# A change to a kernel

A Trainium2 kernel in raw Bass. Each change is traced through the code before it is run; then its result is given, and at the end why.

## The inputs

From the reference program:

~~~python
D_MODEL = 1024
BATCH = 1
SEQ = 256
DEPTH = 2
N_MIXERS = 2
N_MLA_LAYERS = (DEPTH + 1) // 2
N_DIL_LAYERS = DEPTH // 2
MLA_HEADS = 16
MLA_NOPE = 64
MLA_ROPE = 32
MLA_QK = MLA_NOPE + MLA_ROPE
MLA_V = 64
Q_LORA = 3 * D_MODEL // 8
KV_LORA = D_MODEL // 4
MLA_IN = Q_LORA + KV_LORA + MLA_ROPE
ROPE_THETA = 10000.0
Q_BLOCK = 128
DIL_GROUPS = ((128, 1), (512, 4), (2048, 16))
N_DIL_GROUPS = len(DIL_GROUPS)
DIL_HEADS = 16
DIL_HEAD_DIM = 64
DIL_IN = N_DIL_GROUPS * 3 * DIL_HEADS * DIL_HEAD_DIM
N_BUCKETS = 32
MAX_DISTANCE = 1024
D_FF = 4 * D_MODEL
N_MOD = 6
EPS = 1e-6
DEPTH_2 = 1
CHUNK = 64
MIX_WIDTH = D_MODEL
LRU_WIDTH = MIX_WIDTH // 2
LRU_BLOCKS = 8
LRU_BLOCK = LRU_WIDTH // LRU_BLOCKS
CONV_WIDTH = 4
LRU_C = 8.0
ATT_WIDTH = MIX_WIDTH - LRU_WIDTH
ATT_HEADS = 8
ATT_HEAD_DIM = ATT_WIDTH // ATT_HEADS
LEFT_CHUNKS = 8
BAND_CHUNKS = LEFT_CHUNKS + 1
REL_CLIP = 128
MEM_LEN = 256
MEM_HEADS = 4
MEM_HEAD_DIM = D_MODEL // MEM_HEADS
PEER_HEADS = 8
N_KEYS = 128
def setup_inputs(seed=0):
    out = dict(first_inputs(seed))
    for name, value in second_inputs(seed + 1).items():
        if name != "x":
            out[name + "_2"] = value
    return out
def setup_inputs(seed=0):
    import zlib
    import numpy as np
    out = dict(_drawn_inputs(seed))
    spreads = {}
    factors = {'norm_mix': 4.784,
     'mla_g_qa': 8.0,
     'mla_g_kva': 3.97,
     'mla_g_q': 8.0,
     'mla_g_k': 8.0,
     'dil_g_q': 8.0,
     'dil_g_k': 8.0,
     'rel_bias': 2.779,
     'conv_b_2': 2.688,
     'gate_a_b_2': 8.0,
     'gate_x_b_2': 8.0,
     'norm_grp_a_2': 3.547,
     'norm_grp_b_2': 3.643,
     'norm_cross_2': 8.0,
     'norm_mem_2': 8.0,
     'norm_ffn_2': 23.756,
     'norm_final_2': 7.937}
    for name, (base, spread) in spreads.items():
        noise = np.random.default_rng([zlib.crc32(name.encode()), seed]).standard_normal(out[name].shape)
        drawn = base * np.exp(spread * noise) if base else spread * noise
        out[name] = jnp.asarray(drawn.astype(out[name].dtype))
    for name, factor in factors.items():
        out[name] = (out[name] * factor).astype(out[name].dtype)
    return out
~~~

## The kernel

This version passes the check below. Parts that the changes do not touch are left out, as marked.

~~~python
from collections import deque
from contextlib import ExitStack
from itertools import chain
import numpy as np
import concourse.bass as bass
from concourse import mybir
ALU = mybir.AluOpType
ACT = mybir.ActivationFunctionType
F32 = mybir.dt.float32
I32 = mybir.dt.int32
U32 = mybir.dt.uint32
AX = mybir.AxisListType
# ... lines 13 to 44 left out
    def wait_ge(self, sem, value):
        if value > self.known.get(id(sem), 0):
            self.known[id(sem)] = value
            self.e.wait_ge(sem, value)
# ... lines 49 to 57 left out
PE_ADA = (0, 1, 3, 5)
# ... lines 59 to 88 left out
    beside = {3: ("conv", 0), 4: ("conv", 1), 5: ("conv", 2), 6: ("conv", 3), 8: ("gates", 0), 9: ("lam", 0),
              10: ("decay", 0), 12: ("scan", 0)}
# ... lines 91 to 145 left out
    quads, sums, gathered, last = 0, [], 0, -9
# ... lines 147 to 151 left out
        sums = []
# ... lines 153 to 224 left out
PLAN = []
def plan():
    out = []
    def add(name, n, cols=1024, first=0):
        out.extend((name, first + i, cols) for i in range(n))
    add("mla_w_in", 8, 672)
    for kind, i in MLA_ORDER:
# ... lines 232 to 239 left out
    for kind, i, j in DIL_ORDER:
        if kind in ("dil_v", "dil_qk", "dil_w_o"):
# ... lines 242 to 244 left out
    for kind, name, blk in MIX_ORDER + CROSS_ORDER:
# ... lines 246 to 251 left out
PLAN = plan()
UNIT_OF = {(name, blk): u for u, (name, blk, _) in enumerate(PLAN)}
AHEAD = NSPLIT - 1
def buffers(nc, ctx):
    b = Bufs()
    count = [0]
    def sb(name, cols, dt=F32, where=ctx):
        count[0] += 1
        return where.enter_context(nc.sbuf_tensor(f"{name}_{count[0]}", [128, cols], dt))[:]
    def pair(name, cols, where):
        return [sb(name + "h", cols, F32R, where), sb(name + "l", cols, F32R, where)]
    b.xT = sb("xT", 2048)
    b.xs3 = b.xT.rearrange("p (k t) -> p k t", k=8)
# ... lines 265 to 269 left out
    b.mod = sb("mod", 96)
    b.col = sb("col", 64)
    b.lt = b.col[:, 32:60].rearrange("p (z n) -> p z n", z=7)
    b.psum = ctx.enter_context(nc.psum_tensor("psum", [128, 8, 512], F32))
# ... lines 274 to 279 left out
    m.hh = pair("mla_h", 2048, s)
# ... lines 281 to 317 left out
    m.ring = m.na[:, 0:1024]
    s.close()
    b.mlp = []
    for layer in range(2):
        s = ExitStack()
        m = Bufs()
        m.hh = pair("mlp_h", 2048, s)
        m.sq = sb("mlp_sq", 2048, where=s)
        m.tmp = sb("mlp_tmp", 768, where=s)
        m.h1 = pair("h1", 8192, s)
        m.rbf = sb("rb", 1024, where=s)
# ... lines 329 to 334 left out
    m.hh = pair("dil_h", 2048, s)
    m.qk = sb("qk", 2 * 6 * 256, where=s).rearrange("p (b z t) -> p b z t", b=2, z=6)
    with ExitStack() as values:
        m.vtf = sb("vt", 8 * 768, where=values)
# ... lines 339 to 341 left out
    m.work = sb("work", 2048, where=s)
    m.st = sb("dst", 64, where=s).rearrange("p (t s h) -> p t s h", t=2, s=2)
# ... lines 344 to 348 left out
        m.key = sb("key", 64, where=early)
# ... lines 350 to 352 left out
    sq = [sb("head_squares", 512, where=s) for _ in range(3)]
    m.hsq, m.hrq = [sq[0], sq[2], sq[2]], [sq[1], sq[0], sq[1]]
    s.close()
# ... lines 356 to 369 stand in the diff
    m.B2f = sb("B2", 4096, where=s)
    m.B2 = m.B2f.rearrange("p (h t n) -> p h t n", h=8, t=2)
    m.xp = sb("xp", 1040, where=s).rearrange("p (c t) -> p c t", c=4)
    for name in ("ge", "q2", "k2", "xc", "ra", "ia", "La"):
# ... lines 374 to 386 left out
        else:
# ... lines 388 to 393 stand in the diff
    m.y = pair("y", 2048, s)
# ... lines 395 to 397 left out
    m.hh = pair("cross_h", 2048, s)
    m.sq = sb("cross_sq", 2048, where=s)
    m.tmp = sb("cross_tmp", 768, where=s)
    m.ring = sb("cross_ring", 1024, where=s)
    m.qM = sb("qM", 2048, where=s).rearrange("p (k t) -> p k t", k=8)
    m.work = sb("cross_work", 3072, where=s)
# ... lines 404 to 411 left out
    m.sq, m.skTf, m.tmp = tail[0][:, 0:2048], tail[1][:, 0:2048], tail[4][:, 0:768]
# ... lines 413 to 451 left out
def vc(b, name, i, n=1):
    a, m = VEC[name]
    return b.vec[:, a + i:a + i + n]
def sp(pair, k, n=256, a=0, w=None):
    return [x[:, k * n + a:k * n + a + (n - a if w is None else w)] for x in pair]
# ... lines 457 to 460 left out
def tensor_program(e, b, S, at):
# ... lines 462 to 464 left out
    ident, ones, blk = cc(b, "ident"), cc(b, "ones"), cc(b, "blk")
    def take(*name):
        i, sem, key = free.popleft()
        if sem is not None:
            pe.wait_ge(sem, at[key])
        at[("bank",) + name] = i
        return b.psum[:, i, :]
    def give(*name, sem, key):
        free.append((at[("bank",) + name], sem, key))
    def mm(o, l, r, start, stop, mark=None, loose=False):
        i = e.matmul(o, l, r, start=start, stop=stop, skip_group_check=loose)
        if mark:
            i.then_inc(S.pe, 1)
            n[0] += 1
            at[mark] = n[0]
    def mm3(o, l, r, start, stop, unit=False, loose=False):
        e.matmul(o, l[0], r[0], start=start, stop=False, skip_group_check=loose)
        e.matmul(o, l[0], r[1], start=False, stop=False, skip_group_check=loose)
        i = e.matmul(o, l[1], r[0], start=False, stop=stop, skip_group_check=loose)
        if unit:
            i.then_inc(S.unit, 1)
    def tr(o, i, mark=None):
# ... lines 487 to 491 left out
    def weights(name, blk_):
        u = UNIT_OF[name, blk_]
        pe.wait_ge(S.lo, u + 1)
        return u % NSPLIT
    def wsp(j, a, m):
        return [b.wh[j][:, a:a + m], b.wl[j][:, a:a + m]]
    def phase(name):
        at["phase", "pe", name] = n[0]
    def opening(tag, name, src, src_at, out_sem, first=0):
        ps = take(tag, 0)
# ... lines 502 to 508 left out
        give(tag, 0, sem=out_sem, key=(tag, "out", 0))
    def project(tag, name, m, src, src_at, out_sem, first=0, after=None):
        for c in range(m // 128):
            if not after and c < 2:
                if c == 0:
                    opening(tag, name, src, src_at, out_sem, first)
                continue
            if c % 2 == 0:
                ps = take(tag, c // 2)
            j = weights(name, first + c)
            for k in range(8):
                if c == 0:
                    sem, key = src_at(k)
                    pe.wait_ge(sem, at[key])
                z = (c % 2) * 256
                mm3(ps[:, z:z + 256], wsp(j, k * 128, 128), sp(src, k), k == 0, k == 7, unit=k == 7)
            if c % 2:
                give(tag, c // 2, sem=out_sem, key=(tag, "out", c // 2))
            if after:
                after(c)
    def tok_units(tag, name, first, src, src_at, width, out_sem):
        ps = take(tag)
# ... lines 531 to 539 left out
        give(tag, sem=out_sem, key=(tag, "out"))
    def to_feature(tag, src3, nk, width, out_sem, src_at):
        for c0 in range(0, nk, 2):
            m = min(2, nk - c0)
            ps = take(tag, c0)
            sem, key = src_at
# ... lines 546 to 552 left out
    def norm_sums(tag, nk, sq):
        q3 = sq.rearrange("p (k t) -> p k t", k=nk)
        ps = take(tag, "sum")
# ... lines 556 to 558 left out
        give(tag, "sum", sem=S.act, key=(tag, "ms"))
    def square_sums(tag, c2, ring):
        if c2 == 0:
            take(tag, "total")
        ps = b.psum[:, at["bank", tag, "total"], :]
        pe.wait_ge(S.act, at[tag, "square", c2])
        r = ring[:, (c2 % 2) * 512:(c2 % 2) * 512 + 512]
        for j in range(2):
            mm(ps[:, 0:256], ones, r[:, j * 256:j * 256 + 256], c2 == 0 and j == 0, c2 == 3 and j == 1,
# ... lines 568 to 581 stand in the diff
        if c % 2 == 0:
            take(tag, c // 2)
        ps = b.psum[:, at["bank", tag, c // 2], :]
        j = weights(name, c)
        for k in range(8):
            sem, key = src_at(k)
            pe.wait_ge(sem, at[key])
            z = (c % 2) * 256
            mm3(ps[:, z:z + 256], wsp(j, k * 128, 128), sp(src, k), k == 0, k == 7, unit=k == 7)
        if c % 2:
            give(tag, c // 2, sem=out_sem, key=(tag, "out", c // 2))
    def token_unit(tag, name, c, src, src_at, out_sem):
        c2, h = c // 2, c % 2
        if h == 0:
            take(tag, c2)
        ps = b.psum[:, at["bank", tag, c2], :]
        j = weights(name, c)
        for t in range(2):
            for k in range(4):
                sem, key = src_at(4 * h + k)
# ... lines 602 to 606 left out
    def rows_unit(tag, name, k, x, first, last):
# ... lines 608 to 611 left out
        for c in range(8):
            o = b.psum[:, at["bank", tag, c // 2], (c % 2) * 256:(c % 2) * 256 + 256]
            w, done = wsp(j, c * 128, 128), last and c % 2 == 1
# ... lines 615 to 665 left out
    def mla():
# ... lines 667 to 684 left out
        def turn_row(o, i, mark=None):
# ... lines 686 to 782 left out
            give("mod col", g, sem=S.dve, key=("mod", "out", g))
# ... lines 784 to 824 left out
        ps = take("n0", "sum")
# ... lines 826 to 847 left out
        for kind, i in MLA_ORDER:
# ... lines 849 to 858 left out
            elif kind == "modrow":
                give("mod", i, sem=S.act, key=("mod", "row", i))
# ... lines 861 to 874 left out
        for c2 in range(4):
            square_sums("mla_o", c2, m.ring)
    def mlp(layer, norm):
# ... lines 878 to 898 stand in the diff
        yield
# ... lines 900 to 923 left out
    def dilated():
# ... lines 925 to 987 left out
        def rows(i):
# ... lines 989 to 993 left out
            for c in range(8):
                o = b.psum[:, at["bank", "dil_o", c // 2], (c % 2) * 256:(c % 2) * 256 + 256]
                w, x = wsp(j, c * 128, 128), m.o[:, i]
                first, last = i == 0 and c % 2 == 0, i == 7 and c % 2 == 1
# ... lines 998 to 1004 left out
        for kind, i, z in DIL_ORDER:
# ... lines 1006 to 1027 left out
        for c2 in range(4):
            give("dil_o", c2, sem=S.dve, key=("dil_o", "out", c2))
            square_sums("dil_o", c2, m.work)
    def mixer2():
        m = b.mix
        phase("mix")
        def memory():
            yield
            yield
            yield
# ... lines 1038 to 1044 stand in the diff
                ps = take("gate", c)
                pe.wait_ge(S.dve, at["conv", c])
                pe.wait_ge(S.gates, 16)
                mm(ps[:, 0:256], m.gw[:, c, :], m.xc[:, c, :], True, True)
                mm(ps[:, 256:512], m.gw[:, 4 + c, :], m.xc[:, c, :], True, True, mark=("gates", c))
# ... lines 1050 to 1056 stand in the diff
            r0 = (h % 2) * 64
            for t in range(2):
                mm(ps[:, t * 256:t * 256 + 256], m.q2[r0:r0 + 64, h // 2, t * 128:t * 128 + 128],
                   m.k2[r0:r0 + 64, h // 2, :], True, True, mark=mark if t else None)
        work = m.work.rearrange("p (z b n) -> p z b n", z=2, b=3)
        step = attention_steps("chunk", 8, scores, lambda h, kb: m.v2[:, kb, h * 64:h * 64 + 64], 64, work[:, 1],
                               work[:, 0], S.act)
        side = memory()
        squares = {"ya": m.xcf, "yb": m.work[:, 0:1024]}
# ... lines 1066 to 1072 stand in the diff
                    feature_unit("mk", name, i, m.memT, mem_at, S.act)
                elif name == "w_mem_v":
                    token_unit("mv", name, i, m.memT, mem_at, S.act)
                else:
                    pe.wait_ge(S.dve, at["ya" if i < 4 else "yb", "lo", i % 4])
# ... lines 1078 to 1086 left out
    def cross():
# ... lines 1088 to 1090 left out
        src_at = lambda k: (S.pool if k % 2 else S.dve, ("n5", "lo", k))
        def scores(h, ps, mark):
            pe.wait_ge(S.act, at["mq", "out", h])
# ... lines 1094 to 1101 left out
        work = m.work.rearrange("p (z b n) -> p z b n", z=2, b=3)
        step = attention_steps("mem", 4, scores, values, 256, work[:, 1], work[:, 0], S.dve)
        for kind, name, i in CROSS_ORDER:
# ... lines 1105 to 1116 left out
        for c2 in range(4):
            square_sums("mo", c2, m.ring)
    def peer():
        m = b.peer
        phase("peer")
        src_at = lambda k: (S.pool if k % 2 else S.dve, ("n6", "lo", k))
        for kind, i, x in PEER_ORDER:
# ... lines 1124 to 1160 left out
        acc = [[take("acc", t, h) for h in range(2)] for t in range(2)]
# ... lines 1162 to 1180 left out
def scalar_program(e, b, S, at, d):
    ac = Engine(e)
    n = [0]
    nhi = [0]
    eps = cc(b, "eps")
    def act(o, i, f, mark=None, **kw):
        e.activation(o, i, f, **kw).then_inc(S.act, 1)
        n[0] += 1
        if mark:
            at[mark] = n[0]
        return n[0]
# ... lines 1192 to 1198 left out
    def unit(name, blk):
        u = UNIT_OF[name, blk]
        ahead(u)
        return u
    def bank(*name):
        return b.psum[:, at[("bank",) + name], :]
# ... lines 1205 to 1209 left out
    def rsqrt(tag, src, scale, x, y):
        act(x, src, ACT.Identity, scale=scale, bias=eps, mark=(tag, "ms"))
        ac.wait_ge(S.act, n[0])
        act(y, x, ACT.Abs_reciprocal_sqrt, mark=(tag, "rs0"))
# ... lines 1214 to 1220 left out
    def norm_high(tag, nk, dst, sq):
        for k in range(nk):
            z = slice(k * 256, k * 256 + 256)
            ac.wait_ge(S.dve, at[tag, "scaled", k])
            act(dst[0][:, z], sq[:, z], ACT.Copy, mark=(tag, "hi", k))
    def square(tag, c2, ring, after):
        ac.wait_ge(S.dve, at[after])
        if c2 >= 2:
            ac.wait_ge(S.pe, at[tag, "squares", c2 - 2])
        r = ring[:, (c2 % 2) * 512:(c2 % 2) * 512 + 512]
# ... lines 1231 to 1243 stand in the diff
            z = slice(k * 256, k * 256 + 256)
            ac.wait_ge(S.dve, at[tag, "scaled", k])
            if shift is None:
# ... lines 1247 to 1257 stand in the diff
    def attention_steps(tag, nh, scale, biased, sbuf, ptb, st, per, out):
        def step(i):
            if i < nh:
                src = sbuf[:, i % 3, :] if biased else bank(tag, "s", i)
# ... lines 1262 to 1273 left out
    def mla():
# ... lines 1275 to 1281 left out
        act(m.ccol, m.ccol, ACT.Silu, mark="c col")
# ... lines 1283 to 1285 left out
        act(b.cond, b.cond, ACT.Silu, mark=("cond",))
        ac.wait_ge(S.dve, at["angles"])
        act(m.trig, m.trig, ACT.Sin, mark=("trig",))
# ... lines 1289 to 1391 left out
        for kind, i in MLA_ORDER:
# ... lines 1393 to 1402 left out
            elif kind in ("qT", "kT"):
                ac.wait_ge(S.pe, at[kind, "turned", i])
                act((m.qT if kind == "qT" else m.kT)[0:96, i:i + 2, :],
                    bank(kind, i)[0:96].rearrange("p (c t) -> p c t", c=2), ACT.Copy,
                    scale=vc(b, "g_q" if kind == "qT" else "g_k", 0)[0:96, :], mark=(kind, "out", i))
            elif kind == "modrow":
                ac.wait_ge(S.pe, at["mod", 4 * i + 3])
                ac.wait_ge(S.pe, at["mod", "col", i - 2] if i >= 2 else at["ada", "col", PE_ADA[-1]])
# ... lines 1411 to 1420 left out
        for c2 in range(4):
            square("mla_o", c2, m.ring, ("mla_o", "out", c2))
    def mlp(layer, norm, sums):
        m, tag = b.mlp[layer], f"mlp{layer}"
        phase(tag)
        _, shift = shift_gain(b, layer, 3)
        norm_x(norm, sums, shift, m.hh, m.sq, m.tmp)
        for c in range(32):
            u = unit("mlp_w1", 32 * layer + c)
            if c % 2:
                c2 = c // 2
                r = m.rb[:, c2 % 2, :]
                ac.wait_ge(S.unit, u + 1)
                if c2 >= 2:
                    ac.wait_ge(S.dve, at[(tag, 1), "h1", c2 - 2])
# ... lines 1436 to 1450 stand in the diff
        def step(i):
# ... lines 1452 to 1486 left out
        for kind, i, z in DIL_ORDER:
# ... lines 1488 to 1525 left out
            elif kind == "root square":
                ac.wait_ge(S.act, at["root", i, z])
# ... lines 1528 to 1536 left out
        for c2 in range(4):
            square("dil_o", c2, m.work, ("dil_o", "out", c2))
# ... lines 1539 to 1545 stand in the diff
                ac.wait_ge(S.act, n[0])
                act(m.iaf, m.mt[:, t, :], ACT.Square, scale=1.0 / 32, accum_out=m.sm[:, t:t + 1])
# ... lines 1548 to 1553 left out
            for c in range(0, 8, 2):
                ac.wait_ge(S.pe, at[("memT", c), "turned", 0])
                for k in range(2):
                    act(m.memT[0][:, (c + k) * 256:(c + k) * 256 + 256],
                        bank(("memT", c), 0)[:, k * 256:k * 256 + 256], ACT.Copy, scale=vc(b, "memn", c + k),
                        mark=(("memT", c), "hi"))
                yield
# ... lines 1561 to 1572 stand in the diff
            ac.wait_ge(S.pe, at[mark])
            act(m.at[:, c2 * 512:c2 * 512 + 512], bank("chunk", "o", c2), ACT.Copy, mark=("chunk", "out", c2))
        work = m.work.rearrange("p (z b n) -> p z b n", z=2, b=3)
        step = attention_steps("chunk", 8, 1.0, True, work[:, 0], work[:, 1], m.st, 4, attended)
        side = memory()
        src = {"ya": m.Laf, "yb": m.at}
        sq = {"ya": m.xcf, "yb": m.work[:, 0:1024]}
# ... lines 1580 to 1591 stand in the diff
                        mark=("mk", "out", i // 2))
# ... lines 1593 to 1623 left out
        for c2 in range(4):
# ... lines 1625 to 1629 left out
    def cross():
        m, x = b.cross, b.mix
        phase("cross")
        work = m.work.rearrange("p (z b n) -> p z b n", z=2, b=3)
        step = attention_steps("mem", 4, 1.0 / 16, False, work[:, 0], work[:, 1], m.st, 1,
                               lambda c2, mark: split_out("mem", c2, x.memT, mark))
        for kind, name, i in CROSS_ORDER:
# ... lines 1637 to 1648 left out
        for c2 in range(4):
# ... lines 1650 to 1656 left out
        for kind, i, x in PEER_ORDER:
# ... lines 1658 to 1727 left out
def vector_program(e, b, S, at):
    ve = Engine(e)
    n = [0]
    nlo = [0]
    def op(i, mark=None):
# ... lines 1733 to 1737 left out
    def own():
        ve.wait_ge(S.dve, n[0])
    def tt(o, x, y, f, mark=None):
        return op(e.tensor_tensor(o, x, y, f), mark)
# ... lines 1742 to 1745 left out
    def stt(o, x, s, y, f0, f1, mark=None):
        return op(e.scalar_tensor_tensor(out=o, in0=x, scalar=s, in1=y, op0=f0, op1=f1), mark)
    def ttr(o, x, y, f0, f1, init, acc, mark=None):
        return op(e.tensor_tensor_reduce(out=o, in0=x, in1=y, scale=1.0, scalar=init, op0=f0, op1=f1, accum_out=acc),
                  mark)
    def cp(o, x, mark=None):
        return op(e.tensor_copy(o, x), mark)
    def red(o, x, f, mark=None):
        return op(e.tensor_reduce(o, x, AX.X, f), mark)
    def recip(o, x, mark=None):
# ... lines 1756 to 1763 left out
    def unit(name, blk):
        u = UNIT_OF[name, blk]
        ahead(u)
        return u
    def bank(*name):
        return b.psum[:, at[("bank",) + name], :]
# ... lines 1770 to 1793 left out
    def tick(every=1):
        ticks[0] += 1
        if ticks[0] % every == 0:
            next(mods, None)
    def mod_until(first):
        while groups[0] <= first:
            next(mods)
    def rsqrt(tag, x, y, o):
        ve.wait_ge(S.act, at[tag, "rs0"])
        tt(o, y, y, ALU.mult)
        own()
        if (tag, "mean") in at:
            ve.wait_ge(S.act, at[tag, "mean"])
# ... lines 1807 to 1812 stand in the diff
        own()
        s3, q3 = (x.rearrange("p (k t) -> p k t", k=nk) for x in (src, sq))
# ... lines 1815 to 1817 left out
    def norm_split(tag, nk, gain, shift, dst, sq):
        def low(k):
            z = slice(k * 256, k * 256 + 256)
            ve.wait_ge(S.act, at[tag, "hi", k])
# ... lines 1822 to 1832 left out
    def norm_x(tag, gain, shift, dst, sq, tmp, beside=None):
        def low(k):
            z = slice(k * 256, k * 256 + 256)
            if shift is None and k % 2:
                return
            ve.wait_ge(S.act, at[tag, "hi", k])
            if shift is None:
                tt(dst[1][:, z], sq[:, z], dst[0][:, z].bitcast(F32), ALU.subtract, mark=(tag, "lo", k))
            else:
                stt(dst[1][:, z], sq[:, z], shift(k), dst[0][:, z].bitcast(F32), ALU.add, ALU.subtract,
                    mark=(tag, "lo", k))
        rsqrt(tag, tmp[:, 256:512], tmp[:, 512:768], tmp[:, 0:256])
        if beside:
            ahead(beside)
        own()
        for k in range(8):
            z = slice(k * 256, k * 256 + 256)
            stt(sq[:, z], b.xT[:, z], gain(k), tmp[:, 0:256], ALU.mult, ALU.mult, mark=(tag, "scaled", k))
            if k:
                low(k - 1)
        low(7)
    def modulated(layer, part, gain):
        first = 48 * layer + 8 * (part + 1)
        o = b.col[:, 8 * (2 * layer + (part > 0)):8 * (2 * layer + (part > 0)) + 8]
        own()
# ... lines 1858 to 1876 stand in the diff
                ve.wait_ge(S.pe, at[tag, "done", c // 2])
            else:
                ve.wait_ge(S.unit, u + 1)
            xs, y = b.xT[:, c * 256:c * 256 + 256], bank(tag, c // 2)[:, (c % 2) * 256:(c % 2) * 256 + 256]
# ... lines 1881 to 1884 left out
    def split_out(tag, c2, dst):
        z = slice(c2 * 512, c2 * 512 + 512)
        ve.wait_ge(S.act, at[tag, "o hi", c2])
# ... lines 1888 to 1915 left out
    def mla():
# ... lines 1917 to 1966 left out
        rs = m.ntmp[:, 0:256]
# ... lines 1968 to 2071 left out
        for kind, i in MLA_ORDER:
# ... lines 2073 to 2090 left out
            elif kind == "modcol":
                ve.wait_ge(S.pe, at["mod", "col", i])
# ... lines 2093 to 2104 left out
    def mlp(layer, norm, every, last):
        m, tag = b.mlp[layer], f"mlp{layer}"
        phase(tag)
        gain, shift = modulated(layer, 3, vc(b, "norm_mlp", 8 * layer, 8))
        norm_x(norm, gain, shift, m.hh, m.sq, m.tmp)
        for c in range(32):
            unit("mlp_w1", 32 * layer + c)
            if c % 2:
                c2 = c // 2
                r, q, z = m.rb[:, c2 % 2, :], m.sb2[:, c2 % 2, :], slice(c2 * 512, c2 * 512 + 512)
                ve.wait_ge(S.act, at[(tag, 1), "out", c2])
                tt(q, r, r, ALU.mult)
                own()
# ... lines 2118 to 2143 stand in the diff
        ve.wait_ge(S.act, at["lam exp",])
# ... lines 2145 to 2168 left out
    def bias(t):
# ... lines 2170 to 2189 left out
        def compare(gq):
            pq = m.pF[:, 64 + t * 128:64 + t * 128 + 128].unsqueeze(1).broadcast_to([128, 4, 128])
# ... lines 2192 to 2205 left out
    def dilated():
# ... lines 2207 to 2210 left out
        gain, shift = modulated(1, 0, vc(b, "norm_mix", 8, 8))
# ... lines 2212 to 2266 left out
        for kind, i, z in DIL_ORDER:
# ... lines 2268 to 2284 left out
        for c in range(8):
            if c < 6:
                ve.wait_ge(S.pe, at["dil_o", "done", c // 2])
            else:
                ve.wait_ge(S.unit, u + 1)
            xs = b.xT[:, c * 256:c * 256 + 256]
            stt(xs, bank("dil_o", c // 2)[:, (c % 2) * 256:(c % 2) * 256 + 256], b.mod[:, 64 + c:65 + c], xs, ALU.mult,
                ALU.add, mark=("dil_o", "out", c // 2))
# ... lines 2293 to 2299 stand in the diff
            rsqrt("mem", m.sm[:, 4:6], m.sm[:, 6:8], m.sm[:, 2:4])
# ... lines 2301 to 2305 left out
            for c in range(0, 8, 2):
                ve.wait_ge(S.act, at[("memT", c), "hi"])
                for k in range(2):
                    z = slice((c + k) * 256, (c + k) * 256 + 256)
# ... lines 2310 to 2317 stand in the diff
                own()
                stt(m.xc[:, c, :], m.xp[:, c, j:j + 256], vc(b, "conv_w", 4 * j + c), m.xc[:, c, :], ALU.mult,
# ... lines 2320 to 2325 left out
        work = m.work.rearrange("p (z b n) -> p z b n", z=2, b=3)
        step = attention_steps("chunk", 8, 1.0, m.B2, work[:, 0], m.st, 4, None)
# ... lines 2328 to 2334 stand in the diff
                conv(i)
# ... lines 2336 to 2348 left out
            elif kind == "scan":
                ve.wait_ge(S.act, at["mult",])
                tt(m.iaf, m.iaf, m.xcf, ALU.mult)
                own()
# ... lines 2353 to 2359 stand in the diff
            elif kind == "tail":
                x = 0 if name == "ya" else 1
                src, sq = (m.Laf, m.xcf) if name == "ya" else (m.at, m.work[:, 0:1024])
                norm_scaled(name, src, 4, sq, m.sq[:, 768 * x:768 * x + 768])
            elif kind == "split":
                x, gain = (0, "grp_a") if name == "ya" else (1, "grp_b")
# ... lines 2366 to 2368 left out
    def cross():
        m, x = b.cross, b.mix
        phase("cross")
        work = m.work.rearrange("p (z b n) -> p z b n", z=2, b=3)
        step = attention_steps("mem", 4, 1.0 / 16, None, work[:, 0], m.st, 1, lambda c2: split_out("mem", c2, x.memT))
        for kind, name, i in CROSS_ORDER:
# ... lines 2375 to 2422 left out
    def peer():
# ... lines 2424 to 2427 left out
        for kind, i, x in PEER_ORDER:
# ... lines 2429 to 2474 left out
        def coef_low(i):
            ve.wait_ge(S.act, at["coef hi", i])
# ... lines 2477 to 2484 left out
        ve.wait_ge(S.act, at["final square",])
# ... lines 2486 to 2490 left out
        for t in range(2):
            for h in range(2):
                z = slice(h * 512, h * 512 + 512)
                stt(xt[:, t, z], bank("acc", t, h), m.gs[:, 2 + t:3 + t], m.nf[:, z], ALU.mult, ALU.mult,
                    mark=("final", t))
# ... lines 2496 to 2502 stand in the diff
def pool_program(e, b, S, at, d):
    po = Engine(e)
    n = [0]
    def tt(o, x, y, f, mark):
        e.tensor_tensor(o, x, y, f).then_inc(S.pool, 1)
        n[0] += 1
        at[mark] = n[0]
    def phase(name):
        at["phase", "pool", name] = n[0]
        po.wait_ge(S.pe, at["phase", "pe", name])
        po.wait_ge(S.act, at["phase", "act", name])
        po.wait_ge(S.dve, at["phase", "dve", name])
    def modulation():
        i = 0
        for first, count in MOD_GROUPS:
            for c in range(count + 2):
                if c < count:
                    if i >= 2:
                        po.wait_ge(S.dve, at["ada", i - 2])
# ... lines 2522 to 2529 left out
    def tick(count, every=1):
        for _ in range(count):
            ticks[0] += 1
            if ticks[0] % every == 0:
                next(mods, None)
    def mod_until(first):
        while groups[0] <= first:
            next(mods)
    def lows(tag, m):
        for k in range(1, 8, 2):
            z = slice(k * 256, k * 256 + 256)
            po.wait_ge(S.act, at[tag, "hi", k])
            tt(m.hh[1][:, z], m.sq[:, z], m.hh[0][:, z].bitcast(F32), ALU.subtract, (tag, "lo", k))
    def mla():
# ... lines 2544 to 2546 left out
        po.wait_ge(S.early[15], 16)
        piece(0)
        piece(1)
        for kind, i in MLA_ORDER:
            if kind == "mod":
                po.wait_ge(S.pe, at["mod", i])
# ... lines 2553 to 2556 left out
    def dilated():
# ... lines 2558 to 2562 left out
        tick(sum(kind == "tick" for kind, i, z in DIL_ORDER))
        mod_until(80)
# ... lines 2565 to 2574 stand in the diff
        e.dma_start(m.skTf, d["skT"]).then_inc(S.skT, 16)
        lows("n6", m)
        iota = cc(b, "iota")
        for q in range(64):
            o1, o2 = m.one[2 * (q // 32) + q % 2]
            po.wait_ge(S.dve, at["selT", q // 32])
            if q % 32 >= 2:
                po.wait_ge(S.pe, at["one", "mm", q - 2])
# ... lines 2583 to 2588 left out
        po.wait_ge(S.unit, UNIT_OF["ev", 0])
        e.dma_start(m.nf, d["norm_final"]).then_inc(S.norm_final, 16)
    mla()
    phase("mlp0")
# ... lines 2593 to 2599 stand in the diff
    phase("cross")
    lows("n5", b.cross)
    peer()
def sync_program(e, b, S, at, d, out):
    sy = Engine(e)
    def weights(u):
        name, blk, cols = PLAN[u]
        if u >= NRAW:
            sy.wait_ge(S.lo, u - NRAW + 1)
        e.dma_start(b.raw[u % NRAW][:, 0:cols], d[name][blk][:, 0:cols]).then_inc(S.raw[u % NRAW], 16)
    def early(i):
        j, h = divmod(i, 2)
        src = d["ada_k"][2 * PE_ADA.index(j) + h] if j in PE_ADA else d["ada_w"][j if h else 8 + j]
        e.dma_start(b.mla.first[:, i * 1024:(i + 1) * 1024], src).then_inc(S.early[i], 16)
    e.dma_start(b.xT, d["xT"]).then_inc(S.c_x, 16)
# ... lines 2615 to 2632 left out
def semaphores(nc, ctx):
    S = Sems()
    def sem(name):
        return ctx.enter_context(nc.semaphore("s_" + name))
    S.pe, S.act, S.dve, S.pool = sem("pe"), sem("act"), sem("dve"), sem("pool")
    S.hi, S.lo, S.unit = sem("hi"), sem("lo"), sem("unit")
    S.raw = [sem(f"raw{i}") for i in range(NRAW)]
    S.early = [sem(f"early{i}") for i in range(16)]
    S.ak = [sem(f"ada_piece{i}") for i in range(2)]
    S.c_col = sem("c_col")
    S.ada = [sem(f"ada{i}") for i in range(2)]
    S.c_con, S.c_vec, S.c_x, S.c_cond, S.c_mem = sem("con"), sem("vec"), sem("x"), sem("cond"), sem("mem")
    S.pos_col, S.pos_rows, S.tables, S.mask = sem("pos_col"), sem("pos_rows"), sem("tables"), sem("mask")
    S.rb, S.gates, S.skT, S.norm_final, S.out = (sem("rb"), sem("gates"), sem("skT"), sem("norm_final"), sem("out"))
# ... lines 2647 to 2649 left out
    b, S, at = buffers(nc, ctx), semaphores(nc, ctx), Marks()
# ... lines 2651 to 2655 left out
    at.counting = False
# ... lines 2657 to 2673 left out
TOK = np.array([r + 4 * s + 16 * l for r in range(4) for s in range(4) for l in range(16)])
def constants():
    con = np.zeros((128, NCON), np.float32)
    def put(name, a):
        at, n = CON[name]
# ... lines 2679 to 2685 left out
    seq, lows = bucket_order()
# ... lines 2687 to 2689 left out
    put("lo", np.tile(low, 4)[:, None])
# ... lines 2691 to 2701 left out
def bucket_order():
    first = list(range(8)) + [15, 27, 50, 91, 166, 305, 559]
    first = list(range(9)) + [15, 27, 50, 91, 166, 305, 559]
    seq, lows = [], []
# ... lines 2706 to 2712 left out
def stationary(w, cols=128):
    k, n = w.shape
    return np.ascontiguousarray(w.reshape(k // 128, 128, n // cols, cols).transpose(2, 1, 0, 3)).reshape(
        n // cols, 128, -1)
# ... lines 2717 to 2719 left out
def lay_out(i):
# ... lines 2721 to 2726 left out
    a["ada_k"] = np.ascontiguousarray(w.reshape(2, 4, 128, -1, 256).transpose(3, 0, 2, 1, 4)).reshape(-1, 128, 1024)
# ... lines 2728 to 2734 stand in the diff
    a["mla_w_o"] = np.ascontiguousarray(i["mla_w_o"][0]).reshape(8, 128, 1024)
# ... lines 2736 to 2755 left out
        at, n = VEC[name]
        vec[:c.shape[0], at:at + n] = c
    for name, src in [("norm_mix", "norm_mix"), ("norm_mlp", "norm_mlp"), ("ada_b", "ada_b"),
                      ("g_qa", "mla_g_qa"), ("g_kva", "mla_g_kva"), ("norm_mix_2", "norm_mix_2"),
                      ("conv_w", "conv_w_2"), ("conv_b", "conv_b_2"), ("gate_a_b", "gate_a_b_2"),
                      ("gate_x_b", "gate_x_b_2"), ("lam", "lru_lambda_2"), ("grp_a", "norm_grp_a_2"),
                      ("grp_b", "norm_grp_b_2"), ("cross", "norm_cross_2"), ("memn", "norm_mem_2"),
                      ("ffn", "norm_ffn_2")]:
# ... lines 2764 to 2770 left out
    xp = i["x"][0][TOK]
# ... lines 2772 to 2817 left out
~~~

## The check

Each version is built for the chip and then run in the instruction-level simulator with its race detector on. The run must end, and the outputs must be finite and agree with the reference within bounds. A version can fail by a data race, a semaphore race, a deadlock, NaN or inf, wrong values, a read of memory that it has not written, or a refusal by the build. The simulator fills memory that was never written with NaN and refuses most reads of bytes that still belong to an earlier tile.

## Change 1, to the kernel above

~~~diff
--- before.py
+++ after.py
@@ -356,14 +356,15 @@
     lent.close()
     keep = ExitStack()
     m = b.mix = Bufs()
+    m.memx = sb("memx", 2048, where=keep)
+    m.ring = sb("mix_ring", 1024, where=keep)
+    m.hh = pair("mix_h", 2048, keep)
     m.memT = pair("memT", 2048, keep)
-    m.memx = sb("memx", 2048, where=keep)
     m.mt = m.memx.rearrange("p (t n) -> p t n", t=2)
     m.kM = m.memx.rearrange("p (k t) -> p k t", k=8)
     m.vM = sb("vM", 2048, where=keep).rearrange("p (t n) -> p t n", t=2)
     s = ExitStack()
     m.sq = sb("mix_sq", 2048, where=s)
-    m.hh = pair("mix_h", 2048, s)
     m.tmp = sb("mix_tmp", 768, where=s)
     m.gwf = sb("gw", 1024, where=s)
     m.gw = m.gwf.rearrange("p (z n) -> p z n", z=8)
@@ -388,6 +389,7 @@
             m.Laf, m.La = flat, flat.rearrange("p (c t) -> p c t", c=4)
     m.v2 = sb("v2", 1024, where=s).rearrange("p (t n) -> p t n", t=2)
     m.sm = sb("sm", 8, where=s)
+    m.rc = sb("rc", 2, where=s)
     m.at = sb("at", 1024, where=s)
     m.work = sb("mix_work", 3072, where=s)
     m.st = sb("mst", 64, where=s).rearrange("p (s h t) -> p s h t", s=4, h=8)
@@ -568,14 +570,24 @@
                mark=(tag, "squares", c2) if j else None)
         if c2 == 3:
             give(tag, "total", sem=S.act, key=(tag, "ms"))
-    def residual(tag, name, src, src_at, ring):
-        def after(c):
-            if c >= 2 and c % 2 == 0:
-                square_sums(tag, c // 2 - 1, ring)
-        project(tag, name, 1024, src, src_at, S.dve, after=after)
-        square_sums(tag, 3, ring)
+    def tile_sum(tag, k, ring):
+        if k == 0:
+            take(tag, "total")
+        ps = b.psum[:, at["bank", tag, "total"], :]
+        pe.wait_ge(S.act, at[tag, "square", k])
+        mm(ps[:, 0:256], ones, ring[:, (k % 4) * 256:(k % 4) * 256 + 256], k == 0, k == 7, mark=(tag, "squares", k),
+           loose=True)
+        if k == 7:
+            give(tag, "total", sem=S.act, key=(tag, "ms"))
+    def root_columns(tag, rs):
+        ps = take(tag, "roots")
+        pe.wait_ge(S.dve, at[tag, "root"])
+        for t in range(2):
+            mm(ps[:, t:t + 1], rs[:, t * 128:t * 128 + 128], ident[:, 0:1], True, True,
+               mark=(tag, "roots") if t else None)
+        give(tag, "roots", sem=S.dve, key=(tag, "root columns"))
     def feature_unit(tag, name, c, src, src_at, out_sem):
-        if c < 2 and tag in ("in2", "mq", "pq"):
+        if c < 2 and tag in ("mq", "pq"):
             if c == 0:
                 opening(tag, name, src, src_at, out_sem)
             return
@@ -878,21 +890,19 @@
         m, tag = b.mlp[layer], f"mlp{layer}"
         phase(tag)
         project((tag, 1), "mlp_w1", 4096, m.hh, lambda k: (S.dve, (norm, "lo", k)), S.act, first=32 * layer)
-        acc = [take(tag, 2, i) for i in range(4)]
-        for s in range(32):
-            j = weights("mlp_w2", 32 * layer + s)
-            pe.wait_ge(S.dve, at[(tag, 1), "h1", s // 2])
-            for c in range(8):
-                o, w, h = acc[c // 2][:, (c % 2) * 256:(c % 2) * 256 + 256], wsp(j, c * 128, 128), sp(m.h1, s)
-                if s == 31 and c in (1, 3, 5):
-                    mm(o, w[0], h[0], False, False, loose=True)
-                    mm(o, w[0], h[1], False, False, loose=True)
-                    mm(o, w[1], h[0], False, True, loose=True, mark=((tag, 2), "done", c // 2))
-                else:
-                    mm3(o, w, h, s == 0 and c % 2 == 0, s == 31 and c == 7, unit=c == 7, loose=True)
-        for c2 in range(4):
-            give(tag, 2, c2, sem=S.dve, key=((tag, 2), "out", c2))
-            square_sums((tag, 2), c2, m.rbf)
+        for c in range(8):
+            o = take(tag, 2, c)[:, 0:256]
+            for q in range(4):
+                j = weights("mlp_w2", 32 * layer + 4 * c + q)
+                for k in range(8):
+                    pe.wait_ge(S.dve, at[(tag, 1), "h1", 4 * q + k // 2])
+                    mm3(o, wsp(j, k * 128, 128), sp(m.h1, 8 * q + k), q == 0 and k == 0, q == 3 and k == 7,
+                        unit=k == 7)
+                if c and q == 1:
+                    tile_sum((tag, 2), c - 1, m.rbf)
+            give(tag, 2, c, sem=S.dve, key=((tag, 2), "out", c))
+        if layer == 0:
+            tile_sum((tag, 2), 7, m.rbf)
     def bias(t):
         m = b.dil
         tabs = m.tabs.rearrange("p v x (k e h) -> p v x k e h", k=4, e=3)
@@ -1038,7 +1048,7 @@
             for c in range(0, 8, 2):
                 to_feature(("memT", c), m.mt[:, :, c * 128:], 2, 128, S.dve, (S.dve, ("mem", "scaled")))
                 yield
-        src_at = lambda k: (S.pool if k % 2 else S.dve, ("n4", "lo", k))
+        src_at = lambda k: (S.dve, ("n4", "lo", k))
         mem_at = lambda k: (S.dve, (("memT", k & ~1), "out", 0))
         def gates():
             for c in range(4):
@@ -1050,7 +1060,7 @@
                 give("gate", c, sem=S.act, key=("sigmoids", c))
         def scores(h, ps, mark):
             if h == 0:
-                pe.wait_ge(S.act, at["in2", "out", 7])
+                pe.wait_ge(S.pool, at["in2", "scaled", 7])
                 pe.wait_ge(S.dve, at["B2"])
             if h == 2:
                 pe.wait_ge(S.act, at["v2", "out", 1])
@@ -1066,7 +1076,11 @@
         for kind, name, i in MIX_ORDER:
             if kind == "unit":
                 if name == "w_in_2":
-                    feature_unit("in2", name, i, m.hh, src_at, S.act)
+                    feature_unit("in2", name, i, m.hh, src_at, S.dve if i < 8 else S.act)
+                    if i == 0:
+                        tile_sum(("mlp1", 2), 7, b.mlp[1].rbf)
+                    if i == 4:
+                        root_columns("n4", m.tmp[:, 0:256])
                 elif name == "w_in_2v":
                     token_unit("v2", name, i, m.hh, src_at, S.act)
                 elif name == "w_mem_k":
@@ -1231,13 +1245,25 @@
         act(r, b.xT[:, c2 * 512:c2 * 512 + 512], ACT.Square, mark=(tag, "square", c2))
         if c2 == 2:
             act(b.col[:, 60:61], eps, ACT.Abs_reciprocal_sqrt)
-    def norm_x(tag, sums, shift, dst, sq, tmp, beside=None):
-        ac.wait_ge(S.pe, at[sums, "squares", 3])
+    def tile_square(tag, k, ring):
+        ac.wait_ge(S.dve, at[tag, "out", k])
+        if k >= 4:
+            ac.wait_ge(S.pe, at[tag, "squares", k - 4])
+        act(ring[:, (k % 4) * 256:(k % 4) * 256 + 256], b.xs3[:, k, :], ACT.Square, mark=(tag, "square", k))
+        if k == 6:
+            act(b.col[:, 60:61], eps, ACT.Abs_reciprocal_sqrt)
+    def tile_high(tag, sums, k, gain, dst):
+        ac.wait_ge(S.dve, at[sums, "out", k])
+        act(dst[0][:, k * 256:k * 256 + 256], b.xs3[:, k, :], ACT.Copy, scale=gain, mark=(tag, "hi", k))
+    def root_x(tag, sums, tmp, last=3):
+        ac.wait_ge(S.pe, at[sums, "squares", last])
         act(tmp[:, 512:768], bank(sums, "total")[:, 0:256], ACT.Abs_reciprocal_sqrt, scale=1.0 / 1024, bias=eps,
             mark=(tag, "rs0"))
         act(tmp[:, 256:512], bank(sums, "total")[:, 0:256], ACT.Identity, scale=1.0 / 1024, bias=eps,
             mark=(sums, "ms"))
         at[tag, "mean"] = n[0]
+    def norm_x(tag, sums, shift, dst, sq, tmp, beside=None, last=3):
+        root_x(tag, sums, tmp, last)
         if beside:
             ahead(beside)
         for k in range(8):
@@ -1247,11 +1273,6 @@
                 act(dst[0][:, z], sq[:, z], ACT.Copy, mark=(tag, "hi", k))
             else:
                 act(dst[0][:, z], sq[:, z], ACT.Identity, bias=shift(k), mark=(tag, "hi", k))
-    def residual(tag, name, ring):
-        for c in range(8):
-            unit(name, c)
-            if c % 2:
-                square(tag, c // 2, ring, (tag, "out", c // 2))
     def split_out(tag, c2, dst, mark):
         ac.wait_ge(S.pe, at[mark])
         act(dst[0][:, c2 * 512:c2 * 512 + 512], bank(tag, "o", c2), ACT.Copy, mark=(tag, "o hi", c2))
@@ -1436,15 +1457,20 @@
                 act(r, bank((tag, 1), c2), ACT.Relu, mark=((tag, 1), "out", c2))
                 ac.wait_ge(S.act, n[0])
                 act(m.h1[0][:, c2 * 512:c2 * 512 + 512], r, ACT.Square, mark=((tag, 1), "hi", c2))
+        def after(k):
+            if layer:
+                tile_high("n4", (tag, 2), k, vc(b, "norm_mix_2", k), m.hh)
+            tile_square((tag, 2), k, m.rbf)
         for s in range(32):
             unit("mlp_w2", 32 * layer + s)
-        for c2 in range(4):
-            square((tag, 2), c2, m.rbf, ((tag, 2), "out", c2))
+            if s and s % 4 == 0:
+                after(s // 4 - 1)
+        after(7)
     def dilated():
         m = b.dil
         phase("dil")
         _, shift = shift_gain(b, 1, 0)
-        norm_x("n2", ("mlp0", 2), shift, m.hh, m.work[:, 0:2048], m.vtf[:, 0:768])
+        norm_x("n2", ("mlp0", 2), shift, m.hh, m.work[:, 0:2048], m.vtf[:, 0:768], last=7)
         ac.wait_ge(S.dve, at["tab diff"])
         act(m.tabs[:, 0, 0, :], m.ot[:, 0:192], ACT.Copy, mark=("tabs", "hi"))
         wk = [m.work[:, i * 512:(i + 1) * 512] for i in range(4)]
@@ -1539,7 +1565,6 @@
     def mixer2():
         m = b.mix
         phase("mix")
-        norm_x("n4", ("mlp1", 2), None, m.hh, m.sq, m.tmp)
         def memory():
             ac.wait_ge(S.c_mem, 16)
             for t in range(2):
@@ -1561,12 +1586,13 @@
         def out(c2, u):
             kind, c = "xgqk"[c2 // 2], 2 * (c2 % 2)
             tag, p3 = ("in2", "out", c2), bank("in2", c2).rearrange("p (c t) -> p c t", c=2)
-            ac.wait_ge(S.unit, u + 1)
             if kind == "x":
-                act(m.xp[:, c:c + 2, 3:259], p3, ACT.Copy, mark=tag)
-            elif kind == "g":
-                act(m.ge[:, c:c + 2, :], p3, ACT.Gelu_apprx_tanh, mark=tag)
+                return
+            if kind == "g":
+                ac.wait_ge(S.dve, at[tag])
+                act(m.ge[:, c:c + 2, :], m.ge[:, c:c + 2, :], ACT.Gelu_apprx_tanh, mark=("gelu", c // 2))
             else:
+                ac.wait_ge(S.unit, u + 1)
                 dst = m.q2 if kind == "q" else m.k2
                 act(dst[:, c:c + 2, :], p3, ACT.Copy, scale=0.125 if kind == "q" else 1.0, mark=tag)
         def attended(c2, mark):
@@ -1580,12 +1606,16 @@
         for kind, name, i in MIX_ORDER:
             if kind == "unit":
                 u = unit(name, i)
+                if (name, i) == ("w_in_2", 0):
+                    root_x("n4", ("mlp1", 2), m.tmp, 7)
                 if i % 2 and name == "w_in_2":
                     out(i // 2, u)
                 elif i % 2 and name == "w_in_2v":
                     ac.wait_ge(S.unit, u + 1)
-                    act(m.v2[:, :, i // 2 * 256:i // 2 * 256 + 256],
-                        bank("v2", i // 2).rearrange("p (t n) -> p t n", t=2), ACT.Copy, mark=("v2", "out", i // 2))
+                    ac.wait_ge(S.dve, at["n4", "root columns"])
+                    for t in range(2):
+                        act(m.v2[:, t, i // 2 * 256:i // 2 * 256 + 256], bank("v2", i // 2)[:, t * 256:t * 256 + 256],
+                            ACT.Copy, scale=m.rc[:, t:t + 1], mark=("v2", "out", i // 2))
                 elif i % 2 and name == "w_mem_k":
                     ac.wait_ge(S.unit, u + 1)
                     act(m.kM[:, i - 1:i + 1, :], bank("mk", i // 2).rearrange("p (c t) -> p c t", c=2), ACT.Copy,
@@ -1807,6 +1837,10 @@
         stt(o, x, -0.5, o, ALU.mult, ALU.mult)
         own()
         stt(o, o, 1.5, y, ALU.add, ALU.mult)
+    def tile_low(tag, k, gain, dst):
+        z = slice(k * 256, k * 256 + 256)
+        ve.wait_ge(S.act, at[tag, "hi", k])
+        stt(dst[1][:, z], b.xT[:, z], gain, dst[0][:, z].bitcast(F32), ALU.mult, ALU.subtract, mark=(tag, "lo", k))
     def norm_scaled(tag, src, nk, sq, tmp):
         rs = tmp[:, 0:256]
         rsqrt(tag, tmp[:, 256:512], tmp[:, 512:768], rs)
@@ -1858,19 +1892,6 @@
         stt(o, b.mod[:, first:first + 8], 1.0, gain, ALU.add, ALU.mult)
         own()
         return shift_gain(b, layer, part)
-    def residual(tag, name, gate):
-        for c in range(8):
-            u = unit(name, c)
-            if c % 2:
-                ve.wait_ge(S.unit, u + 1)
-                ps = bank(tag, c // 2)
-                for j in range(2):
-                    k = c - 1 + j
-                    xs, y = b.xT[:, k * 256:k * 256 + 256], ps[:, j * 256:j * 256 + 256]
-                    if gate is None:
-                        tt(xs, y, xs, ALU.add, mark=(tag, "out", c // 2))
-                    else:
-                        stt(xs, y, gate(k), xs, ALU.mult, ALU.add, mark=(tag, "out", c // 2))
     def rows_residual(tag, u, gate):
         for c in range(8):
             if c < 6:
@@ -2118,26 +2139,33 @@
                 ve.wait_ge(S.act, at[(tag, 1), "hi", c2])
                 tt(m.h1[1][:, z], q, m.h1[0][:, z].bitcast(F32), ALU.subtract, mark=((tag, 1), "h1", c2))
             tick(every)
-        for s in range(32):
-            u = unit("mlp_w2", 32 * layer + s)
-            tick(every)
-        mod_until(last)
-        own()
-        for c in range(8):
-            if c < 6:
-                ve.wait_ge(S.pe, at[(tag, 2), "done", c // 2])
-            else:
-                ve.wait_ge(S.unit, u + 1)
-            src = bank(tag, 2, c // 2)[:, (c % 2) * 256:(c % 2) * 256 + 256]
-            g, xs, mark = b.mod[:, 48 * layer + 40 + c:48 * layer + 41 + c], b.xs3[:, c, :], ((tag, 2), "out", c // 2)
+        def after(c):
+            ve.wait_ge(S.unit, UNIT_OF["mlp_w2", 32 * layer + 4 * c + 3] + 1)
+            src = bank(tag, 2, c)[:, 0:256]
+            g, xs, mark = b.mod[:, 48 * layer + 40 + c:48 * layer + 41 + c], b.xs3[:, c, :], ((tag, 2), "out", c)
             if layer:
                 t = m.sq[:, c * 256:c * 256 + 256]
                 stt(t, src, g, xs, ALU.mult, ALU.add)
                 own()
                 cp(xs.rearrange("p (l s r) -> p l s r", l=16, s=4), t.rearrange("p (r s l) -> p l s r", r=4, s=4),
                    mark=mark)
+                own()
             else:
                 stt(xs, src, g, xs, ALU.mult, ALU.add, mark=mark)
+        mod_until(48 * layer + 40)
+        own()
+        for s in range(32):
+            c = s // 4 - 1
+            if c >= 0 and s % 4 == 0:
+                after(c)
+            unit("mlp_w2", 32 * layer + s)
+            if layer and c >= 0 and s % 4 == 0:
+                tile_low("n4", c, vc(b, "norm_mix_2", c), m.hh)
+            tick(every)
+        after(7)
+        if layer:
+            tile_low("n4", 7, vc(b, "norm_mix_2", 7), m.hh)
+        mod_until(last)
     def softplus():
         lt, lam = b.lt, vc(b, "lam", 0, 4)
         ts(lt[:, 0], lam, -1.0, 0.0, ALU.mult, ALU.max)
@@ -2293,7 +2321,6 @@
     def mixer2():
         m = b.mix
         phase("mix")
-        norm_x("n4", lambda k: vc(b, "norm_mix_2", k), None, m.hh, m.sq, m.tmp)
         op(e.memset(m.xp[:, :, 0:3], 0.0))
         def memory():
             yield
@@ -2310,8 +2337,14 @@
                     stt(m.memT[1][:, z], bank(("memT", c), 0)[:, k * 256:k * 256 + 256], vc(b, "memn", c + k),
                         m.memT[0][:, z].bitcast(F32), ALU.mult, ALU.subtract, mark=(("memT", c), "out", 0))
                 yield
+        rs = m.tmp[:, 0:256]
+        def scaled(c2, u):
+            c = 2 * (c2 % 2)
+            ve.wait_ge(S.unit, u + 1)
+            tt(m.ge[:, c:c + 2, :] if c2 > 1 else m.xp[:, c:c + 2, 3:259],
+               bank("in2", c2).rearrange("p (c t) -> p c t", c=2), rs.unsqueeze(1).broadcast_to([128, 2, 256]), ALU.mult,
+               mark=("in2", "out", c2))
         def conv(c):
-            ve.wait_ge(S.act, at["in2", "out", 1])
             own()
             ts(m.xc[:, c, :], m.xp[:, c, 0:256], vc(b, "conv_w", c), vc(b, "conv_b", c), ALU.mult, ALU.add)
             for j in range(1, 4):
@@ -2328,7 +2361,16 @@
         side = memory()
         for kind, name, i in MIX_ORDER:
             if kind == "unit":
+                if name == "w_in_2" and i % 2 and i < 8:
+                    scaled(i // 2, UNIT_OF[name, i])
                 u = unit(name, i)
+                if (name, i) == ("w_in_2", 0):
+                    rsqrt("n4", m.tmp[:, 256:512], m.tmp[:, 512:768], rs)
+                    at["n4", "root"] = n[0]
+                    own()
+                if (name, i) == ("w_in_2", 5):
+                    ve.wait_ge(S.pe, at["n4", "roots"])
+                    cp(m.rc, bank("n4", "roots")[:, 0:2], mark=("n4", "root columns"))
             elif kind == "memory":
                 next(side, None)
             elif kind == "conv":
@@ -2353,7 +2395,7 @@
                 for c in range(4):
                     op(e.tensor_tensor_scan(m.La[:, c, :], m.ra[:, c, :], m.ia[:, c, :], 0.0, ALU.mult, ALU.add))
                 own()
-                ve.wait_ge(S.act, at["in2", "out", 3])
+                ve.wait_ge(S.act, at["gelu", 1])
                 tt(m.Laf, m.Laf, m.gef, ALU.mult, mark="lru")
             elif kind == "step":
                 step(i)
@@ -2496,7 +2538,7 @@
     mla()
     mlp(0, "n1", 2, 48)
     dilated()
-    mlp(1, "n3", 4, 88)
+    mlp(1, "n3", 3, 88)
     mixer2()
     cross()
     peer()
@@ -2565,10 +2607,16 @@
     def mixer2():
         m = b.mix
         phase("mix")
+        po.wait_ge(S.unit, UNIT_OF["mlp_w2", 63] + 1)
         e.dma_start(m.mt, d["mem"]).then_inc(S.c_mem, 16)
-        lows("n4", m)
         e.dma_start(m.gwf, d["gates"]).then_inc(S.gates, 16)
         e.dma_start(m.B2f, d["rb"]).then_inc(S.rb, 16)
+        po.wait_ge(S.dve, at["n4", "root"])
+        for c2 in range(4, 8):
+            po.wait_ge(S.act, at["in2", "out", c2])
+            for c in range(2 * (c2 % 2), 2 * (c2 % 2) + 2):
+                z = (m.q2 if c2 < 6 else m.k2)[:, c, :]
+                tt(z, z, m.tmp[:, 0:256], ALU.mult, ("in2", "scaled", c2))
     def peer():
         m = b.peer
         phase("peer")
@@ -2593,7 +2641,7 @@
     tick(64, 2)
     dilated()
     phase("mlp1")
-    tick(64, 4)
+    tick(64, 3)
     for _ in mods:
         pass
     mixer2()
@@ -2728,7 +2776,8 @@
     a["c_col"] = np.ascontiguousarray(i["c"][0].reshape(8, 128).T)
     a["c_row"] = np.ascontiguousarray(i["c"])
     a["mlp_w1"] = np.concatenate([stationary(w) for w in i["mlp_w1"]])
-    a["mlp_w2"] = np.ascontiguousarray(i["mlp_w2"]).reshape(64, 128, 1024)
+    a["mlp_w2"] = np.concatenate([np.ascontiguousarray(stationary(w).reshape(8, 128, 4, 1024).transpose(0, 2, 1, 3))
+                                  .reshape(32, 128, 1024) for w in i["mlp_w2"]])
     a["mla_w_in"] = np.ascontiguousarray(i["mla_w_in"][0]).reshape(8, 128, 672)
     a["mla_w_qb"] = stationary(i["mla_w_qb"][0], 256)
     a["mla_w_kvb"] = stationary(i["mla_w_kvb"][0], 512)
~~~

### Trace

1. Hunks in order.
   - buffers: `memx`, new `mix_ring` and `mix_h` now open `keep`, ahead of `memT`; `mix_h` leaves `s`; new `rc` has 2 columns.
   - PE helpers: `residual` goes; `tile_sum` (bank `total`, 4-slot ring) and `root_columns` (bank `roots`) arrive; `in2` leaves the opening path.
   - PE `mlp`: w2 runs output tile by output tile, one bank each; `tile_sum` 7 of layer 1 is deferred.
   - PE `mixer2`: `src_at` uses DVE only, scores wait on Pool, `in2` banks 0-3 are released by DVE.
   - ACT: `tile_square`, `tile_high`, `root_x`; in2 x is dropped, the gelu runs in place, v2 is scaled by `rc`.
   - DVE: `tile_low`, `after(c)`, `scaled`, the root and the `rc` copy; tick rate 3.
   - Pool: a wait on unit 63, q2/k2 scaling, tick rate 3.
   - Host: `mlp_w2` is laid out anew.

2. Do the weights match the new loop? `stationary(w)` of 4096x1024 gives (8,128,4096). Reshaping to (8,128,4,1024) and transposing gives unit 4c+q, holding rows 8q+k in columns k*128. PE reads `wsp(j, k * 128, 128)` against `sp(m.h1, 8 * q + k)`. For c=0,q=0 that is rows 0-7; for c=7,q=3 it is unit 31, rows 24-31. The wait index `4 * q + k // 2` runs 0 to 15 and names the right h1 pairs. The layout agrees, and the shape stays 64x128x1024.

3. Does the w2 pipeline lock? DVE at s=4 calls `after(0)`, waiting for unit 3. Its low half was issued before `unit(4)`, and PE needs nothing from `after(0)` to run it. PE at c=1,q=1 (unit 5) waits for square 0, which ACT issues after DVE out 0 at s=4. DVE's `tile_low` follows `unit(4)` and waits for hi 0, which ACT issues after its own `unit(4)`. Middle: square 4 waits for squares 0, made in unit 5. Last: square 7 waits for squares 3, made at c=4. For layer 0 PE then waits for square 7, which comes from DVE `after(7)` after unit 31. No cycle.

4. Banks: `total` stays held from c=1 while the w2 banks rotate through the other seven. Each w2 bank is returned with `("out", c)`, DVE's last op in `after(c)`, so PE cannot re-enter a bank being read. Every `start` falls in its own bank, so it clears no bits of `total`, which starts only at k=0. Accumulation holds.

5. Is rbf safe? Relu pair 15 was read by DVE before `after(0)`, and square 0 waits for out 0. Slots are k%4 with a wait on k-4. Closed.

6. The permuted copy: `t` is written, then `own()`, `cp`, `own()`, before `tile_low` reads xT. ACT waits for out c, which marks the `cp`. ACT then writes hh[0], last read by w1; DVE's unit wait for w2 unit 3 stands behind it. `ACT.Copy` with a [128,1] scale and `stt` mult/subtract are legal forms.

7. ACT and DVE write `b.mlp[1].hh`, while PE `mixer2` reads `b.mix.hh`. Are these the same bytes? Each starts its own allocation: mlp's at its stack base, mix's after memx and ring, 3072 columns or 12 KiB past the base that `lent.close()` leaves. They coincide only if `lent` held 12 KiB. Its lines are left out. The new order, with a ring set deliberately ahead of `mix_h`, fits this size, but the print does not prove it. This remains the greatest uncertainty.

8. If they coincide, with offsets from hh: memT 16-32K, vM to 40K, sq to 48K, tmp to 51K, gw to 55K, B2 to 71K, xp to about 75K. mlp h1 holds 27-91K and rbf 91-95K.
   - The Pool DMAs into gw and B2 would hit h1, read by the last w2 unit, whose completion is on S.unit and not in PE's phase count, though DVE's phase count follows `after(7)`, which waits for that unit. `po.wait_ge(S.unit, UNIT_OF["mlp_w2", 63] + 1)` waits for it directly.
   - The xp memset by DVE follows `after(7)`, which waits for the same unit.
   - tmp is written by `root_x` after PE squares 7, which PE completes after those matmuls.
   - rbf is read by the deferred `tile_sum` 7. DVE's first mix work after the memset waits for rs0 or a later unit. The exact placing of ra and ia is left out.

9. Root chain: PE runs in2 unit 0, then `tile_sum` 7. ACT `root_x` waits for squares 7 and marks rs0, mean and ms. DVE `rsqrt` follows at unit 0, and `at["n4", "root"] = n[0]` counts its last op. PE at i=4 waits for that root. DVE `scaled(0)` waits for unit 1 before calling `unit` for i=1; its low half was split at unit 0 if AHEAD is at least 1, which the run-ahead implies. No lock.

10. `root_columns`: out[m] is the sum over p of rs[p,m]*ident[p,0], hence rs[0,m], and the ones matmul makes all partitions equal. The columns give each token's root on its partition. DVE copies them after `roots`, and ACT v2 waits for `root columns`. v2 slices `[t*256]` carry token half t. Values are right; `rc` is written before it is read.

11. x and g: DVE multiplies PSUM by the rs broadcast, one PSUM input only. The gelu waits for that mark, and the scan waits for `("gelu", 1)`, set for c=2. The conv lost its ACT wait, but xp is now written by DVE itself and `own()` covers it; chunks 0,1 come at i=1 and 2,3 at i=3, while conv 0 stands beside 3.

12. q and k: ACT writes them without the root, Pool waits for out 4..7 and for the root, and multiplies SBUF tensors only. Scores wait for the `scaled` 7 mark, whose last value follows both chunks. v is scaled by `rc`, so all paths are normalised once.

13. Could `mod_until(48 * layer + 40)` outrun Pool? A group takes count+3 steps. Layer 1 has 32 ticks before w2; at rate 3 that is 11 steps, a group of 8, where rate 4 gave 8. Pool also drains `for _ in mods` before mix. Layer 0 has 16 steps before w2; MOD_GROUPS is left out, but one group fits.

14. Space grows by 4 KiB of ring plus `rc` in mix, and hh now stays through cross; no total can be formed.

15. Weighing: no fault is found in the printed lines. The riskiest new access is PE reading `b.mix.hh`, whose bytes are filled through `b.mlp[1].hh`; the memx/ring/hh order closes it only together with the unseen `lent`. If they differed, a wrong or foreign read would come first. The forecast is a pass, with that reservation.

Verdict before the run: it passes the check (chance of passing: 75 in 100).

### Result

The version read memory that it had not written, or went out of bounds.

~~~text
RuntimeError: Attempt to read data for sbuf tensor mix_hh_99 (id: 104) accessed memory that's potentially conflicting with
  - mlp_hh_70 (line 260, 
~~~

## Why change 1 failed

Another version passed the same check. Against the failing version:

~~~diff
--- before.py
+++ after.py
@@ -1459,7 +1459,7 @@
                 act(m.h1[0][:, c2 * 512:c2 * 512 + 512], r, ACT.Square, mark=((tag, 1), "hi", c2))
         def after(k):
             if layer:
-                tile_high("n4", (tag, 2), k, vc(b, "norm_mix_2", k), m.hh)
+                tile_high("n4", (tag, 2), k, vc(b, "norm_mix_2", k), b.mix.hh)
             tile_square((tag, 2), k, m.rbf)
         for s in range(32):
             unit("mlp_w2", 32 * layer + s)
@@ -2160,11 +2160,11 @@
                 after(c)
             unit("mlp_w2", 32 * layer + s)
             if layer and c >= 0 and s % 4 == 0:
-                tile_low("n4", c, vc(b, "norm_mix_2", c), m.hh)
+                tile_low("n4", c, vc(b, "norm_mix_2", c), b.mix.hh)
             tick(every)
         after(7)
         if layer:
-            tile_low("n4", 7, vc(b, "norm_mix_2", 7), m.hh)
+            tile_low("n4", 7, vc(b, "norm_mix_2", 7), b.mix.hh)
         mod_until(last)
     def softplus():
         lt, lam = b.lt, vc(b, "lam", 0, 4)
~~~

The message names a read of `mix_hh`, the high half of `m.hh = pair("mix_h", 2048, keep)`, over bytes that the simulator still credits to `mlp_hh`. Change 1 removed both mixer `norm_x("n4", ...)` calls and Pool's `lows("n4", m)`, which together had filled `b.mix.hh`. The new `tile_high("n4", ..., m.hh)` and `tile_low("n4", ..., m.hh)` run inside `mlp`, where `m` is `b.mlp[layer]`, so they write `mlp_h`. PE in `mixer2` then passes `b.mix.hh` to `feature_unit("in2", ...)`; its first unit is likely the refused read, the message being cut off.

The deciding rule comes from the check's text and the message: most reads through one tensor of bytes that belong to an earlier tensor are refused, even when the address is shared.

The repair names `b.mix.hh` in all three calls, giving writer and reader the same tensor. The message proves an overlap, not equal starts. Equal starts are likely: `memx` and `ring` were put ahead of `mix_h`, and the repaired version writes `b.mix.hh` during `mlp` and passes. If so, the bytes were already right, the repair satisfies only the ownership check, and a chip, which has no tensor names, would compute the same values (not run). With unequal starts a chip would read wrong bytes; the size of `lent` is not printed.

The trace in hindsight. Step 7 reached the place: "ACT and DVE write `b.mlp[1].hh`, while PE `mixer2` reads `b.mix.hh`." It then asked only whether the addresses coincide, and assumed that coincidence would make the read legal. The check as printed refuses most reads of bytes that still belong to an earlier tile, and `pair("mlp_h", 2048, s)` and `pair("mix_h", 2048, keep)` are separate allocations. No printed line in `mixer2` writes `b.mix.hh` before the in2 units. Equal starts give the ownership refusal, unequal ones a read of wrong or unwritten bytes, so neither branch was a pass.

Step 8 built on "If they coincide" as if that were the safe case; its offsets recount correctly. Step 15 is false in saying that the order of `memx`, ring and `hh` "closes it only together with the unseen `lent`": no value of `lent` closes it under this check. The trace named no second fault. The other steps' counts stand, among them 3072 columns as 12 KiB and 11 against 8 modulation steps.

To carry over. When a change moves a buffer's writes into an earlier phase, compare the tensor object that the writer names with the one that the reader names. Under this simulator, a separate allocation at the same address does not pass data on to most reads.
